# A change to a kernel

A Trainium2 kernel in raw Bass. Each change is traced through the code before it is run; then its result is given, and at the end why.

## The inputs

From the reference program:

~~~python
D_MODEL = 1024
BATCH = 1
SEQ = 1024
DEPTH = 2
DEC_BATCH = 1
DEC_SEQ = 32
PAST_LEN = 128
CHUNK = 64
N_META = 16
HEAD_DIM = 64
N_HEADS = 8
N_KV_HEADS = 2
N_GROUPS = N_HEADS // N_KV_HEADS
IDX_HEADS = 4
IDX_DIM = 64
ROT_DIM = HEAD_DIM // 4
ROPE_THETA = 500000.0
CONV_DIM = D_MODEL // 2
CONV_WIDTH = 3
D_FF = 4 * D_MODEL
TOPK_MAX = 256
Q_BLOCK = 128
EPS = 1e-6
Q_COLS = N_HEADS * HEAD_DIM
KV_COLS = N_KV_HEADS * HEAD_DIM
END_Q = Q_COLS
END_K = END_Q + KV_COLS
END_V = END_K + KV_COLS
END_IQ = END_V + IDX_HEADS * IDX_DIM
END_IK = END_IQ + IDX_DIM
END_IW = END_IK + IDX_HEADS
END_CB = END_IW + CONV_DIM
END_CC = END_CB + CONV_DIM
END_CX = END_CC + CONV_DIM
END_GA = END_CX + D_MODEL
D_IN = END_GA + D_MODEL
kernel_name = "hybrid_dsa_shortconv_stream_step"
_drawn_inputs = setup_inputs
def setup_inputs(seed: int = 0) -> dict:
    key = jax.random.key(seed)
    ks = jax.random.split(key, 16)
    f32 = jnp.float32
    def nrm(k, shape, scale):
        return jax.random.normal(k, shape, f32) * scale
    return {
        "x_prompt": nrm(ks[0], (BATCH, SEQ, D_MODEL), 1.0),
        "x_sample": nrm(ks[1], (DEC_BATCH, DEC_SEQ, D_MODEL), 1.0),
        "cache_k": nrm(ks[2], (DEPTH, DEC_BATCH, PAST_LEN, N_KV_HEADS, HEAD_DIM), 1.0),
        "cache_v": nrm(ks[3], (DEPTH, DEC_BATCH, PAST_LEN, N_KV_HEADS, HEAD_DIM), 1.0),
        "cache_kidx": nrm(ks[4], (DEPTH, DEC_BATCH, PAST_LEN, IDX_DIM), 1.0),
        "state_conv": nrm(ks[5], (DEPTH, DEC_BATCH, CONV_WIDTH - 1, CONV_DIM), 1.0),
        "meta_tokens": nrm(ks[6], (N_META, D_MODEL), 1.0),
        "norm_gains": 1.0 + nrm(ks[7], (DEPTH, 4, D_MODEL), 0.05),
        "w_in": nrm(ks[8], (DEPTH, D_MODEL, D_IN), D_MODEL ** -0.5),
        "conv_w": nrm(ks[9], (DEPTH, CONV_WIDTH, CONV_DIM), CONV_WIDTH ** -0.5),
        "w_attn_out": nrm(ks[10], (DEPTH, Q_COLS, D_MODEL), Q_COLS ** -0.5),
        "w_conv_out": nrm(ks[11], (DEPTH, CONV_DIM, D_MODEL), CONV_DIM ** -0.5),
        "w_o": nrm(ks[12], (DEPTH, D_MODEL, D_MODEL), D_MODEL ** -0.5),
        "w_up": nrm(ks[13], (DEPTH, D_MODEL, D_FF), D_MODEL ** -0.5),
        "w_down": nrm(ks[14], (DEPTH, D_FF, D_MODEL), D_FF ** -0.5),
    }
def setup_inputs(seed=0):
    import zlib
    import numpy as np
    out = dict(_drawn_inputs(seed))
    spreads = {}
    factors = {}
    for name, (base, spread) in spreads.items():
        noise = np.random.default_rng([zlib.crc32(name.encode()), seed]).standard_normal(out[name].shape)
        drawn = base * np.exp(spread * noise) if base else spread * noise
        out[name] = __import__('jax').numpy.asarray(drawn.astype(out[name].dtype))
    for name, factor in factors.items():
        out[name] = (out[name] * factor).astype(out[name].dtype)
    return out
~~~

## The kernel

This version passes the check below. Parts that the changes do not touch are left out, as marked.

~~~python
import numpy as np
import concourse.bass as bass
from concourse import mybir
from contextlib import ExitStack
F32, F32R, U32, BF16 = mybir.dt.float32, mybir.dt.float32r, mybir.dt.uint32, mybir.dt.bfloat16
I32 = mybir.dt.int32
ALU, ACT, AX = mybir.AluOpType, mybir.ActivationFunctionType, mybir.AxisListType
P = 128
D_MODEL, SEQ, DEPTH, DEC_SEQ, PAST = 1024, 1024, 2, 32, 128
CHUNK, N_META, HD, NH, NKV, NIDX, ROT = 64, 16, 64, 8, 2, 4, 16
CONV, D_FF, TOPK_P, TOPK_S, EPS = 512, 4096, 256, 40, 1e-6
GROUP = NH // NKV
KT = D_MODEL // P
META0, NEW0 = SEQ, SEQ + N_META
NTOK = SEQ + N_META + DEC_SEQ
T, NCH = 1074, 3
CW = T // NCH
PAST0, NKEY = NTOK, NTOK + PAST
SPECIAL = SEQ // P
MS = N_META + DEC_SEQ
ORDER = [SPECIAL] + list(range(SPECIAL))
ROWS = [P] * SPECIAL + [MS]
C_IK, C_K, C_V, C_IW = 768, 832, 960, 1088
QC, QG = 1092, 364
NROT = 15
NBLK = 18
# ... lines 27 to 35 left out
EXT = [N_META + P * (i + 1) for i in range(SPECIAL)] + [MS + PAST]
RANKED = [SPECIAL] + list(range(1, SPECIAL))
SC_OFF, MB_OFF = {}, {}
# ... lines 39 to 42 left out
SC_COLS = _o
# ... lines 44 to 47 left out
MB_COLS = _o
# ... lines 49 to 60 left out
def key_tiles(t):
    if t == SPECIAL:
        return [(0, META0, MS, SPECIAL), (MS, PAST0, PAST, SPECIAL + 1)]
    return [(N_META + P * j, P * j, P, j) for j in range(t + 1)] + [(0, META0, N_META, SPECIAL)]
def row_pieces(t):
    return pieces(t) if EXT[t] <= 1024 else [(0, 0, 512), (512, 512, 512)]
NGRP = 9 * NKV
ROW_UNITS = [(i, g) for i in range(NGRP) for g in range(0 if EXT[ORDER[i // NKV]] <= 1024 else -1, GROUP)]
# ... lines 69 to 74 stand in the diff
LAST = [NCH + (KT - 1) * (c + 1) - 1 for c in range(NCH)]
EVENTS = [(0, 0), (0, 1), (1, 0), (0, 2), (1, 1), (1, 2)]
SIDES = [2, 0, 1]
# ... lines 78 to 95 left out
def build(nc, d):
    ctx = ExitStack()
    with ctx:
        names = set()
        def sem(name):
            assert name not in names
            names.add(name)
            return ctx.enter_context(nc.semaphore(name))
# ... lines 104 to 109 left out
        def region(nbytes):
            o = top[0]
            top[0] = (o + nbytes + 31) // 32 * 32
            assert top[0] <= nc.sbuf_usable_end, top[0]
            return o
        def at(name, shape, dt, offset):
            return nc.alloc_sbuf_tensor_at(name, shape, dt, offset=offset)
        def own(name, shape, dt):
            return at(name, shape, dt, region(size(shape, dt)))
# ... lines 119 to 122 left out
        r_q = region(10 * 256 * 4 + 2 * NKEY * 4)
        r_w = region(4 * 1024 * 4)
        X = at("X", [P, KT, T], F32, r_x)
        SC = at("SC", [P, SC_COLS], F32, r_x)
        MB = at("MB", [P, MB_COLS], BF16, r_x + SC_COLS * 4)
        r_e = r_x + SC_COLS * 4 + MB_COLS * 2 + 32
# ... lines 129 to 131 left out
        GB = at("GB", [P, 2, T], F32, r_x + 2 * ROW)
        MA = at("MA", [P, T], F32, r_x + 4 * ROW)
        MBB = at("MBB", [P, T], F32, r_x + 5 * ROW)
        MM = at("MM", [P, 2, T], F32, r_x + 6 * ROW)
        def area(p, ra, rh):
            def put(name, shape, dt, offset):
# ... lines 138 to 144 stand in the diff
                    put("CU", [P, 1080], F32, ra),
                    put("CY", [P, T], F32, ra + 1080 * 4),
                    put("CB", [P, T], F32, ra + 1080 * 4 + ROW),
                    put("CC", [P, T], F32, ra + half),
                    put("GS", [P, 2, T], F32, ra + half + ROW),
                    put("WR", [P, KT - 1, 2, KT, P], F32R, ra),
                    put("SQC", [P, 3, CW], F32, rs),
                    put("SQD", [P, 2, CW], F32, rs + ROW),
                    put("DNC", [P, 2, 3, PIECE], F32, rs + ROW + 2880),
                    put("H", [P, 2, KT, T], F32R, rh),
                    put("HN", [P, KT, T], F32, rh + half),
                    put("KS", [P, 4, NKEY], F32R, rh),
# ... lines 157 to 162 stand in the diff
        PB = at("PB", [P, GROUP, LONG], F32, r_x)
# ... lines 164 to 170 stand in the diff
        RS = at("RS", [P, T], F32, r_q + 3 * ROW)
        W = at("W", [P, 2, 2, KT, P], F32R, r_w)
        ST = at("ST", [P, NBLK, P], F32R, r_w)
        SB = at("SB", [P, QC], F32, r_w + NBLK * P * 4)
        R0 = at("R0", [P, EXT[7]], F32, r_e)
        KH = at("KH", [P, 4, P], F32R, r_w + NBLK * P * 4 + 4384)
        assert NBLK * P * 4 + 4384 + 2048 <= 16384 and QC * 4 <= 4384 and EXT[7] <= QC
        r_m = r_x + SC_COLS * 4
        R1 = at("R1", [P, EXT[7]], F32, r_m)
        QH = at("QH", [P, NH, P], F32R, r_m + 4160)
        PR = at("PR", [P, 3, PAST], F32, r_q + 4 * NKV * HD * 4)
        assert 4160 + 4096 <= MB_COLS * 2 and 3 * PAST <= 4 * NKV * HD
# ... lines 183 to 198 stand in the diff
        for k, n in CONST_COLS.items():
            cst[k] = CST[:, _c:_c + n]
            _c += n
        SQRT = own("SQRT", [P, 1], F32)
        identr = own("identr", [P, P], F32R)
# ... lines 204 to 213 left out
        RDEN = own("RDEN", [P, 3 * GROUP], F32)
# ... lines 215 to 217 left out
        PS = ctx.enter_context(nc.psum_tensor("PS", [P, 8, 512], F32))
# ... lines 219 to 238 left out
        past_in, past_hi, past_lo = sem("past_in"), sem("past_hi"), sem("past_lo")
        past_stored = sem("past_stored")
        proj_done, sb_copied, roped, st_hi, st_lo = (
# ... lines 242 to 248 stand in the diff
        topk_step = sem("topk_step")
        gates_drained, gates_stored = sem("gates_drained"), [sem("gates_stored0"), sem("gates_stored1")]
        cc_drained, conv_drained, conv_step = sem("cc_drained"), sem("conv_drained"), sem("conv_step")
        conv_hi, conv_lo, conv_out = sem("conv_hi"), sem("conv_lo"), sem("conv_out")
# ... lines 253 to 259 stand in the diff
        gate_in = [sem("gate_in0"), sem("gate_in1")]
        half_done = sem("half_done")
        item_done, item_drained = sem("item_done"), sem("item_drained")
# ... lines 263 to 279 left out
        STEPS = [(a, kv, kt) for a in range(9) for kv in range(NKV) for kt in range(len(key_tiles(ORDER[a])))]
        NU = len(STEPS)
        ENDS = [u + 1 for u, (_, _, kt) in enumerate(STEPS) if u + 1 == NU or STEPS[u + 1][2] == 0]
# ... lines 283 to 308 left out
        def _(g_):
            g_.memset(ones[:], 1.0).then_inc(ones_made, 1)
            g_.wait_ge(ones_made, 1)
            g_.sem_inc(raw_split, 2)
            def split(hi, lo, raw, count):
                one = ones[:, 0:1].broadcast_to(list(raw.shape))
                g_.tensor_tensor(hi, raw, one, ALU.mult).then_inc(hi_split, 1)
                g_.wait_ge(hi_split, count)
                g_.tensor_tensor(lo, raw, hi.bitcast(F32), ALU.subtract).then_inc(raw_split, 1)
            def wq_lo(l, k):
                WQ = AREA[l][0]
                g_.wait_ge(wq_hi, l * KT + k + 1)
                g_.tensor_tensor(WQ[:, k, 1, :], RAW[:, k % 2, :], WQ[:, k, 0, :].bitcast(F32), ALU.subtract)\
                  .then_inc(raw_split, 1)
            def edge_add(l, i, j):
                n = (l * NCH + i) * KT + j
                g_.wait_ge(sqe_made, n + 1)
                if j == 0:
                    g_.wait_ge(sumc_done, edge_no(l, 0, i))
                    g_.tensor_tensor(S0[:, :], SQE[:, 0, :], ones[:, 0:1].broadcast_to([P, CW]), ALU.mult)\
                      .then_inc(sqe_added, 1)
                else:
                    g_.wait_ge(sqe_added, n)
                    g_.tensor_tensor(S0[:, :], SQE[:, j % 2, :], S0[:, :], ALU.add).then_inc(sqe_added, 1)
# ... lines 333 to 341 stand in the diff
                          RAW[:, s, 0:KT * P], l * NSLAB + s + 1)
                for s in range(2):
                    g_.wait_ge(turned, (l + 1) * 27)
                    if s == 1:
                        g_.wait_ge(idx_added, (l + 1) * 32)
                        g_.wait_ge(ks_stored, (l + 1) * 9 * 16)
                        g_.wait_ge(cache_out, (l + 1) * 9 * 16)
                    g_.wait_ge(raw_in[s], (l * (NRAW // 2) + KT // 2 + 2) * 16)
# ... lines 350 to 352 left out
                def split_slabs(g0, g1, other=0):
                    with g_.Fori(g0, g1) as g:
                        for s in range(2):
                            g_.wait_ge(raw_in[s], (l * (NRAW // 2) + KT // 2 + g + 1) * 16)
                            g_.wait_ge(slab_done, l * NDONE + g * 2 + s - 1 - other)
# ... lines 358 to 361 left out
                for j in range(KT + 2):
                    i = S_WO + j
                    g_.wait_ge(raw_in[i % 2], (l * (NRAW // 2) + KT // 2 + i // 2 + 1) * 16)
                    if j == 0:
                        g_.wait_ge(slab_done, l * NDONE + S_WO - 1)
                        hi, lo = W[:, 0, 0, :, :], W[:, 0, 1, :, :]
                    elif j < KT:
                        g_.wait_ge(slab_done, l * NDONE + S_WO)
                        hi, lo = WR[:, j - 1, 0, :, :], WR[:, j - 1, 1, :, :]
                    else:
                        g_.wait_ge(item_done, l * len(ITEMS) + NCH)
                        g_.wait_ge(slab_done, l * NDONE + S_WO)
                        hi, lo = W[:, j - KT, 0, :, :], W[:, j - KT, 1, :, :]
                    split(hi.rearrange("p k n -> p (k n)"), lo.rearrange("p k n -> p (k n)"),
                          RAW[:, i % 2, 0:KT * P], l * NSLAB + i + 1)
                for c in range(NCH):
                    for j in range(KT):
                        i = (l * NCH + c) * KT + j
                        ss = SS[:, c * CW:(c + 1) * CW]
                        g_.wait_ge(sqd_made, i + 1)
                        if j == 0:
                            g_.wait_ge(sumc_done, mid_no(l, EVENTS.index((0, c))) + 1)
# ... lines 384 to 389 left out
                for j in range(KT):
                    i = S_DOWN + j
                    g_.wait_ge(raw_in[i % 2], (l * (NRAW // 2) + KT // 2 + i // 2 + 1) * 16)
                    if j == 0:
                        g_.wait_ge(slab_done, (l + 1) * NDONE - 1)
                        hi, lo = W[:, 0, 0, :, :], W[:, 0, 1, :, :]
                    else:
                        g_.wait_ge(slab_done, (l + 1) * NDONE)
                        hi, lo = WD[:, j - 1, 0, :, :], WD[:, j - 1, 1, :, :]
# ... lines 399 to 409 left out
        def _(pe):
# ... lines 411 to 477 left out
            def edge_broadcast(l, w, i):
                pe.wait_ge(dnc_made, edge_no(l, w, i) + 1)
                for p, o in enumerate(PARTS):
                    last = nc.tensor.matmul(PS[:, edge_bank(w, i), o:o + PIECE], ones[0:PIECE, :], DND[0:PIECE, p, :],
                                            start=True, stop=True)
                last.then_inc(rsc_bcast, 1)
# ... lines 484 to 490 stand in the diff
                    t = ORDER[n]
                    m = ROWS[t]
# ... lines 493 to 508 left out
                    if KT - 1 in ks:
                        last.then_inc(proj_done, 1)
# ... lines 511 to 550 left out
                    proj(0, range(4, 8))
                proj(1, range(0, 4))
                edge_sums(l, 0, 2)
# ... lines 554 to 560 stand in the diff
                        if i == 0:
                            pe.wait_ge(sb_copied, (l + 1) * 9)
                        else:
# ... lines 564 to 616 left out
                for s in range(2):
                    slab_in(l, S_GATE + NGATE - 2 + s)
                    pe.wait_ge(gates_drained, (l + 1) * NGATE - 1 + s)
                    for k in range(KT):
                        last = slab_step(s, 3 - 3 * s, H, k, k == 0, k == KT - 1)
                        if s and k in (4, 5):
# ... lines 623 to 630 stand in the diff
                    m, k = ROWS[t], ROW_NO[i, g]
                    if kv == 0 and (i, g - 1) not in ROW_NO:
                        if a != 2 and a < 4:
                            pe.wait_ge(ks_in[a * 2 // 3], (l + 1) * 16)
                        pe.wait_ge(qs_in[a % 3], (l * 3 + a // 3 + 1) * 16)
                    if k >= 2:
                        before, q = ROW_UNITS[k - 2]
                        if q < 0:
                            pe.wait_ge(tail_masked, (l * NKV + before % NKV + 1) * GROUP)
                        else:
                            pe.wait_ge(masked, (l * NGRP + before) * GROUP + q + 1)
# ... lines 642 to 653 left out
                def turn_p(u):
                    a, kv, kt = STEPS[u]
                    t, i = ORDER[a], NKV * a + kv
# ... lines 657 to 666 stand in the diff
                def values(u):
                    a, kv, kt = STEPS[u]
# ... lines 669 to 681 stand in the diff
                turn_p(0)
# ... lines 683 to 689 stand in the diff
                    values(u)
                with pe.Fori(0, NMERGE // 2) as g:
                    for s in range(2):
                        pe.wait_ge(conv_lo, (l + 1) * 4)
                        pe.wait_ge(masked, (l + 1) * NGRP * GROUP)
# ... lines 695 to 829 left out
        def _(act):
            def copy(out, in_):
                return nc.scalar.activation(out, in_, ACT.Copy)
# ... lines 833 to 854 left out
            def h_rows(l, i, js):
                H, HN = AREA[l][12:14]
                for j in js:
                    act.wait_ge(hn_made, (l * NCH + i) * KT + j + 1)
                    copy(H[:, 0, j, side(i)], HN[:, j, side(i)]).then_inc(hq_hi, 1)
            def wq_high(l, ks):
                for k in ks:
                    act.wait_ge(raw_in[k % 2], (l * (NRAW // 2) + k // 2 + 1) * 16)
                    if l:
                        act.wait_ge(ditem_done, (l - 1) * len(DOWNS) + min(LAST[1] + 3 + k, len(DOWNS)))
                    copy(AREA[l][0][:, k, 0, :], RAW[:, k % 2, :]).then_inc(wq_hi, 1)
# ... lines 866 to 877 stand in the diff
            act.wait_ge(inputs_in, 16)
            copy(identr[:], cst["ident"][:]).then_inc(consts_ready, 1)
            for s_ in (gates_drained, up_drained):
# ... lines 881 to 894 left out
            wq_high(0, range(6, 8))
            h_rows(0, 1, range(KT))
# ... lines 897 to 903 stand in the diff
                        return
                    j = RANKED.index(t)
# ... lines 906 to 911 left out
                def copy_out(n):
                    if n >= 9:
                        return
                    m, nn = ROWS[ORDER[n]], l * 9 + n
                    act.wait_ge(proj_done, nn + 1)
                    if n:
# ... lines 918 to 924 stand in the diff
                    if n >= 9:
# ... lines 926 to 932 stand in the diff
                        return
                    t, m, nn = ORDER[n], ROWS[ORDER[n]], l * 9 + n
                    act.wait_ge(roped, nn + 1)
                    act.dma_start(d["kvi"][bass.ds(l, 1), t * P:t * P + m, :].rearrange("a m c -> (a m) c"),
                                  SB[0:m, C_IK:C_IW]).then_inc(cache_out, 16)
                    if n:
                        act.wait_ge(turned, l * 27 + 3 * n)
                    copy(ST[0:m, 0:12, 0:HD],
                         SB[0:m, 0:C_IK].rearrange("p (h c) -> p h c", c=HD)).then_inc(st_hi, 1)
                    for half in range(2):
                        copy(ST[0:m, 12:18:2, half * HD:(half + 1) * HD],
                             SB[0:m, C_IK:C_V].rearrange("p (h c) -> p h c", c=HD)).then_inc(st_hi, 1)
# ... lines 945 to 952 left out
                def cc_copy(j):
                    act.wait_ge(slab_done, l * NDONE + S_CONV + 3 * j + 1)
                    if j:
# ... lines 956 to 962 stand in the diff
                stage(0)
                h_rows(l, 2, range(KT))
# ... lines 965 to 967 left out
                for n, t in enumerate(ORDER):
                    m, nn = ROWS[t], l * 9 + n
# ... lines 970 to 973 left out
                    if n:
                        act.wait_ge(qs_stored, nn * 16)
                        act.wait_ge(ks_stored, nn * 16)
# ... lines 977 to 1000 left out
                def conv_hi_copy(j):
                    act.wait_ge(conv_drained, l * 8 + 2 * j + 2)
                    copy(A[:, 0, 4 + j, :], CB[:, :]).then_inc(conv_hi, 1)
# ... lines 1004 to 1010 left out
                def gate(g, s, rows):
# ... lines 1012 to 1016 left out
                    act.dma_start(rows, GS[:, s, :]).then_inc(gates_stored[s], 16)
# ... lines 1018 to 1021 left out
                def k_load(i):
                    cols = slice(KEY_PARTS[i][0], KEY_PARTS[i][1])
                    act.dma_start(KS[:, :, cols].bitcast(F32), d["ks_keep"][:, :, cols]).then_inc(ks_in[i], 16)
# ... lines 1025 to 1039 left out
                def o_hi_copy(i):
                    a, kv = divmod(i, NKV)
                    t, m = ORDER[a], ROWS[ORDER[a]]
                    act.wait_ge(o_made, (l * 18 + i + 1) * 2)
                    copy(A[:, 0, 2 * kv:2 * kv + 2, t * P:t * P + m], O2[:, i % 2, :, 0:m]).then_inc(o_hi, 1)
                def exponent(i, g):
                    t, c = ORDER[i // NKV], i % 3 * GROUP + g
                    m, row = ROWS[t], prob(PA, i, g)[0:ROWS[t], 0:EXT[t]]
# ... lines 1048 to 1056 stand in the diff
                    if kv == 0 and kt == 0 and 0 < a < 7:
                        q_load(a + 2)
                    act.wait_ge(turned_p, l * NU + u + 1)
                    if u >= 3:
# ... lines 1061 to 1074 stand in the diff
                                      .rearrange("a p c -> p (a c)")).then_inc(gate_in[s], 16)
                def merge_tile(g, s, more):
                    n = l * NMERGE + g * 2 + s
                    act.wait_ge(merge_step, n + 1)
                    copy(H[:, 0, bass.ds(g * 2 + s, 1), :].rearrange("p a n -> p (a n)"), MM[:, s, :])\
# ... lines 1080 to 1084 left out
                act.wait_ge(pv_done, (l + 1) * NU)
# ... lines 1086 to 1091 left out
                for s in range(2):
                    n = l * NMERGE + NMERGE - 2 + s
                    act.wait_ge(merge_step, n + 1)
                    copy(H[:, 0, NMERGE - 2 + s, :], MM[:, s, :]).then_inc(m_hi, 1)
                def wo_item(n):
# ... lines 1097 to 1100 left out
                    nc.scalar.activation(SQC[:, n % 3, :], PS[:, n % 6, 0:CW], ACT.Square).then_inc(sqc_made, 1)
                    copy(X[:, j, c * CW:(c + 1) * CW], PS[:, n % 6, 0:CW]).then_inc(item_drained, 1)
                def kept(ap, c):
                    return ap[:, :, c * CW:(c + 1) * CW]
                def mid_load(c):
                    act.dma_start(kept(HN, c), kept(d["x_keep"] if l else d["xT"], c)).then_inc(xt_mid, 16)
                def std_c(e):
                    mean_root(mid_no(l, e), PS[0:PIECE, 6, e * 3:e * 3 + 3])
                def rs_c(e):
                    c = EVENTS[e][1]
                    act.wait_ge(rsc_bcast, mid_no(l, e) + 1)
                    copy(RS[:, c * CW:(c + 1) * CW], PS[:, 7, 0:CW]).then_inc(rsc_copied, 1)
                def h2_rows(c, js):
                    for j in js:
# ... lines 1115 to 1117 left out
                        nc.scalar.activation(H[:, 0, j, cols], X[:, j, cols], ACT.Copy,
                                             scale=cst["gain"][:, l * 32 + 16 + j:l * 32 + 17 + j]).then_inc(h2_hi, 1)
# ... lines 1120 to 1235 left out
        def _(dve):
            V_ = nc.vector
            def newton(q, dn):
# ... lines 1239 to 1251 left out
                V_.tensor_tensor(dn, cst["ident"][0:PIECE, 0:PIECE].unsqueeze(1).broadcast_to([PIECE, 3, PIECE]),
                                 r.unsqueeze(2).broadcast_to([PIECE, 3, PIECE]), ALU.mult).then_inc(dnc_made, 1)
            def edge_newton(l, w, i):
                newton(edge_no(l, w, i), DND[0:PIECE, :, :])
            def edge_add(l, i, j):
# ... lines 1257 to 1262 left out
                else:
                    dve.wait_ge(sqe_added, n)
                    V_.tensor_tensor(S0[:, :], S0[:, :], SQE[:, j % 2, :], ALU.add).then_inc(sqe_added, 1)
            def edge_rows(l, i, js, add=False):
                ALO = AREA[l - 1][2]
                dve.wait_ge(rsc_bcast, edge_no(l, 3, i) + 1)
                dve.wait_ge(xt_edge, ((l - 1) * NCH + i + 1) * 16)
                for j in js:
                    x, n = X[:, j, side(i)], ((l - 1) * NCH + i) * KT + j
                    V_.scalar_tensor_tensor(x, x, cst["gain"][:, l * 32 - 8 + j:l * 32 - 7 + j], PS[:, 7, 0:CW],
                                            ALU.mult, ALU.mult).then_inc(edge_scaled, 1)
# ... lines 1274 to 1276 left out
                    V_.tensor_tensor(x, x, ALO[:, j, side(i)], ALU.add).then_inc(x_edge, 1)
# ... lines 1278 to 1280 left out
            def hn_rows(l, i, js):
                H, HN = AREA[l][12:14]
                dve.wait_ge(rsc_bcast, edge_no(l, 0, i) + 1)
                def lo(j):
                    dve.wait_ge(hq_hi, (l * NCH + i) * KT + j + 1)
                    V_.tensor_tensor(H[:, 1, j, side(i)], HN[:, j, side(i)], H[:, 0, j, side(i)].bitcast(F32),
                                     ALU.subtract).then_inc(hq_lo, 1)
                for j in js:
                    V_.scalar_tensor_tensor(HN[:, j, side(i)], X[:, j, side(i)], cst["gain"][:, l * 32 + j:l * 32 + j + 1],
                                            PS[:, 7 if i == 2 else 6, 0:CW], ALU.mult, ALU.mult).then_inc(hn_made, 1)
                    if j > 1:
                        lo(j - 2)
                if KT - 1 in js:
# ... lines 1294 to 1304 stand in the diff
                dve.wait_ge(sqc_made, l * len(ITEMS) + n + 1)
                if j == 0:
                    V_.tensor_copy(ss, SQC[:, n % 3, :]).then_inc(sqc_added, 1)
                else:
                    if n != NCH:
                        dve.wait_ge(sqc_added, l * len(ITEMS) + n)
                    V_.tensor_tensor(ss, ss, SQC[:, n % 3, :], ALU.add).then_inc(sqc_added, 1)
            def inv_rms_c(l, e):
                newton(mid_no(l, e), DNC[0:PIECE, e % 2, :, :])
            def mid_rows(l, c, js):
                cols = slice(c * CW, (c + 1) * CW)
                dve.wait_ge(rsc_copied, l * 6 + EVENTS.index((0, c)) + 1)
                dve.wait_ge(xt_mid, (l * NCH + c + 1) * 16)
                i = (l * NCH + c) * KT
                def lo(j):
                    dve.wait_ge(h2_hi, i + j + 1)
                    V_.scalar_tensor_tensor(H[:, 1, j, cols], X[:, j, cols],
                                            cst["gain"][:, l * 32 + 16 + j:l * 32 + 17 + j],
                                            H[:, 0, j, cols].bitcast(F32), ALU.mult, ALU.subtract).then_inc(h2_lo, 1)
                for j in js:
                    V_.scalar_tensor_tensor(X[:, j, cols], X[:, j, cols],
                                            cst["gain"][:, l * 32 + 8 + j:l * 32 + 9 + j],
                                            RS[:, cols], ALU.mult, ALU.mult).then_inc(mid_scaled, 1)
# ... lines 1328 to 1330 left out
                    V_.tensor_tensor(X[:, j, cols], X[:, j, cols], HN[:, j, cols], ALU.add).then_inc(x_mid, 1)
# ... lines 1332 to 1340 left out
            for i in range(NCH):
                for j in range(KT):
                    edge_add(0, i, j)
                if i < 2:
                    edge_newton(0, 0, i)
# ... lines 1346 to 1352 stand in the diff
                    t, m, nn = ORDER[n], ROWS[ORDER[n]], l * 9 + n
                    heads = SB[0:m, 0:NROT * HD].rearrange("p (h c) -> p h c", c=HD)
                    cos = cst["rcos"][0:m, t * ROT:(t + 1) * ROT].unsqueeze(1).broadcast_to([m, NROT, ROT])
                    sin = cst["rsin"][0:m, t * ROT:(t + 1) * ROT].unsqueeze(1).broadcast_to([m, NROT, ROT])
                    hr = ROT // 2
                    dve.wait_ge(sb_copied, nn + 1)
                    V_.tensor_tensor(RT[0:m, 0, :, :], heads[:, :, 0:ROT], cos, ALU.mult).then_inc(rope_step, 1)
                    V_.tensor_tensor(RT[0:m, 1, :, 0:hr], heads[:, :, hr:ROT], sin[:, :, 0:hr],
                                     ALU.mult).then_inc(rope_step, 1)
                    V_.tensor_tensor(RT[0:m, 1, :, hr:ROT], heads[:, :, 0:hr], sin[:, :, hr:ROT],
                                     ALU.mult).then_inc(rope_step, 1)
                    if n > 1:
                        dve.wait_ge(idx_added, l * 32 + 4 * max(n - 2, 1))
                    V_.tensor_copy(WI[0:m, n % 2, :], SB[0:m, C_IW:QC]).then_inc(wi_copied, 1)
                    dve.wait_ge(rope_step, (nn + 1) * 3)
                    V_.tensor_tensor(heads[:, :, 0:ROT], RT[0:m, 0, :, :], RT[0:m, 1, :, :],
                                     ALU.add).then_inc(roped, 1)
                def lo_parts(n):
                    if n >= 9:
                        return
                    m, nn = ROWS[ORDER[n]], l * 9 + n
                    dve.wait_ge(roped, nn + 1)
                    dve.wait_ge(st_hi, (nn + 1) * 3)
                    V_.tensor_tensor(ST[0:m, 0:12, HD:P], SB[0:m, 0:C_IK].rearrange("p (h c) -> p h c", c=HD),
                                     ST[0:m, 0:12, 0:HD].bitcast(F32), ALU.subtract).then_inc(st_lo, 1)
                    for half in range(2):
                        V_.tensor_tensor(ST[0:m, 13:18:2, half * HD:(half + 1) * HD],
                                         SB[0:m, C_IK:C_V].rearrange("p (h c) -> p h c", c=HD),
                                         ST[0:m, 12:18:2, 0:HD].bitcast(F32), ALU.subtract).then_inc(st_lo, 1)
                def add_scores(n, h):
# ... lines 1383 to 1386 left out
                    row = SC[0:m, SC_OFF[t]:SC_OFF[t] + EXT[t]]
# ... lines 1388 to 1462 left out
                def row(t):
# ... lines 1464 to 1469 left out
                def kth_large(t, n):
                    m, e, copy = ROWS[t], EXT[t], RANK
# ... lines 1472 to 1553 left out
                V_.memset(MB[:, MB_OFF[0]:MB_OFF[0] + EXT[0]], 0.0).then_inc(mask0, 1)
                dve.wait_ge(mask0, l * 2 + 1)
                V_.memset(MB[0:CHUNK, MB_OFF[0] + N_META + CHUNK:MB_OFF[0] + EXT[0]], -BIG).then_inc(mask0, 1)
# ... lines 1557 to 1560 left out
                def mask_row(i, g):
# ... lines 1562 to 1565 left out
                    if i >= 3:
                        dve.wait_ge(turned_p, l * NU + ENDS[i - 3])
# ... lines 1568 to 1576 left out
                    lo, start = EXT[t] - w, 3e38
                    if lo:
                        dve.wait_ge(tail_masked, (l * NKV + i % NKV) * GROUP + g + 1)
                        start = TAIL[0:m, g:g + 1]
                    V_.tensor_tensor_reduce(prob(PA, i, g)[0:m, lo:lo + w], flat[0:m, c0:c0 + w],
                                            MB[0:m, MB_OFF[t] + lo:MB_OFF[t] + lo + w], -HD ** -0.5, start,
                                            ALU.add, ALU.min, LEAST[0:m, c:c + 1]).then_inc(masked, 1)
                def normalise(i, g):
                    t, c, n = ORDER[i // NKV], i % 3 * GROUP + g, (l * NGRP + i) * GROUP + g + 1
# ... lines 1586 to 1603 stand in the diff
                    dve.wait_ge(o_hi, l * 18 + i + 1)
                    V_.tensor_tensor(A[:, 1, 2 * kv:2 * kv + 2, t * P:t * P + m], O2[:, i % 2, :, 0:m],
                                     A[:, 0, 2 * kv:2 * kv + 2, t * P:t * P + m].bitcast(F32),
                                     ALU.subtract).then_inc(o_lo, 1)
                for i, g in ROW_UNITS:
                    if i < 2:
                        mask_row(i, g)
                for g in range(GROUP):
                    normalise(0, g)
# ... lines 1613 to 1620 stand in the diff
                            outputs(i - 1)
                        if g == 2 and i > 1:
# ... lines 1623 to 1628 stand in the diff
                        n = l * NMERGE + g * 2 + s
                        dve.wait_ge(half_done, n + 1)
                        dve.wait_ge(gate_in[s], (l * 4 + g + 1) * 32)
                        V_.tensor_tensor(ch(MBB[:, :]), bank(3), ch(GB[:, s, :]), ALU.mult)\
# ... lines 1633 to 1638 left out
                        V_.tensor_tensor(MM[:, s, :], MA[:, :], MBB[:, :], ALU.add).then_inc(merge_step, 1)
                        dve.wait_ge(merge_step, n + 1)
                        dve.wait_ge(m_hi, n + 1)
                        V_.tensor_tensor(H[:, 1, bass.ds(g * 2 + s, 1), :].rearrange("p a n -> p (a n)"),
                                         MM[:, s, :],
                                         H[:, 0, bass.ds(g * 2 + s, 1), :].bitcast(F32)
                                         .rearrange("p a n -> p (a n)"), ALU.subtract).then_inc(m_lo, 1)
# ... lines 1646 to 1678 left out
                def down(b, j, s, first=False):
                    row_ = X[:, bass.ds(j, 1), :].rearrange("p a (c n) -> p (a c) n", c=NCH)
# ... lines 1681 to 1762 left out
def _arrays(x_prompt, x_sample, cache_k, cache_v, cache_kidx, state_conv, meta_tokens,
# ... lines 1764 to 1770 left out
    for l in range(DEPTH):
# ... lines 1772 to 1774 left out
        both = _slab(np.concatenate([w_attn_out[l], w_conv_out[l]], 0))
# ... lines 1776 to 1816 left out
~~~

## The check

Each version is built for the chip and then run in the instruction-level simulator with its race detector on. The run must end, and the outputs must be finite and agree with the reference within bounds. A version can fail by a data race, a semaphore race, a deadlock, NaN or inf, wrong values, a read of memory that it has not written, or a refusal by the build. The simulator fills memory that was never written with NaN and refuses most reads of bytes that still belong to an earlier tile. The race detector takes semaphore waits and drains, with what follows from them, as order. Queue order serves between TensorE's matmuls and transposes, except in the row-tile case below; on another engine it does not order a compute instruction's write after an earlier compute instruction's read, whatever the distance. It also counts as data races, when nothing orders them, two engines on one PSUM bank and 32-partition quadrant, reads included; two matmuls from different row tiles of one tiling mode into one bank and quadrant; and two Pool instructions in which different Q7 cores both read or both write the same 16 partitions, the cores being counted from each operand's start partition. A wait on an engine's compute instruction covers its earlier compute instructions. Most reads of SBUF or PSUM bytes last written under another tensor's name are refused, padding included.

## Change 1, to the kernel above

~~~diff
--- before.py
+++ after.py
@@ -69,6 +69,9 @@
 ROW_NO = {u: k for k, u in enumerate(ROW_UNITS)}
 NROW = len(ROW_UNITS)
 LONG = max(EXT)
+BY_ACT = (1, 2)
+def when(g, n):
+    return max(g, 0) * n // GROUP if n >= GROUP else min(max(g, 0), n - 1)
 PIECE = P - 8
 PARTS = (0, PIECE - 1, CW - PIECE)
 ITEMS = [(0, c) for c in range(NCH)] + [(j, c) for c in range(NCH) for j in range(1, KT)]
@@ -138,7 +141,7 @@
                 return at(name + str(p), shape, dt, offset)
             rs, rk, half = ra + 8192 * (KT - 1), rh + 16 * NKEY, KT * T * 4
             assert 2 * CW * 4 <= 2880 and 8192 * (KT - 1) + ROW + 2880 + 6 * PIECE * 4 <= 2 * KT * QC * 4
-            assert 16 * NKEY + 12288 + 2 * GROUP * LONG * 4 + 2048 <= 2 * half
+            assert 16 * NKEY + 12288 + 2 * GROUP * LONG * 4 + 4096 <= 2 * KT * QC * 4
             return (put("WQ", [P, KT, 2, QC], F32R, ra),
                     put("A", [P, 2, KT, T], F32R, ra),
                     put("ALO", [P, KT, T], F32, ra + half),
@@ -157,6 +160,7 @@
                     put("QS", [P, 3, NH, P], F32R, rk),
                     put("PA", [P, 2 * GROUP, LONG], F32, rk + 12288),
                     put("O2", [P, 2, 2, P], F32, rk + 12288 + 2 * GROUP * LONG * 4),
+                    put("OL", [P, GROUP * P], F32, rk + 12288 + 2 * GROUP * LONG * 4 + 2048),
                     put("WD", [P, KT - 1, 2, KT, P], F32R, rh),
                     [put("WE%d_" % i, [P, 2, KT, P], F32R, ra + i * half + (6 * T * 4 + 31) // 32 * 32) for i in range(2)])
         AREA = [area(0, r_a, r_h), area(1, r_h, r_a)]
@@ -164,7 +168,7 @@
         assert GROUP * LONG <= SC_COLS
         def prob(PA, i, g):
             return PA[:, i % 3 * GROUP + g, :] if i % 3 < 2 else PB[:, g, :]
-        V = at("V", [P, 10, NKV * HD], F32, r_q)
+        V = at("V", [P, 10, NKV, 2, HD], F32R, r_q)
         IK = at("IK", [P, 2, NKEY], F32R, r_q + 10 * 256 * 4)
         SQ = at("SQ", [P, 2, T], F32, r_q)
         SS = at("SS", [P, T], F32, r_q + 2 * ROW)
@@ -183,16 +187,21 @@
         PASS = at("PASS", [P, SC_COLS], BF16, r_q + 10 * 256 * 4)
         assert SC_COLS * 2 <= 2 * NKEY * 4
         RANK = at("RANK", [P, EXT[7]], F32, r_q + 10 * 256 * 4)
-        PT = at("PT", [P, 3, 512], F32, r_q + 10 * 256 * 4)
+        PT = at("PT", [P, 3, 512], F32R, r_q + 10 * 256 * 4)
+        PL = [at("PL%d" % i, [P, 512], F32R, o) for i, o in enumerate((r_e, r_e + 2048, r_q + 10 * 256 * 4 + 6144))]
+        assert 6144 + 2048 <= 2 * NKEY * 4 and 4096 <= QC * 4
         r_f = r_q + 10 * NKV * HD * 4
         SQE = at("SQE", [P, 2, CW], F32, r_f)
-        DND = at("DND", [P, 3, PIECE], F32, r_f + 2880)
+        VP = at("VP", [P, NKV * HD], F32, r_q + 4 * NKV * HD * 4 + 3 * PAST * 4)
         S0 = at("S0", [P, CW], F32, r_q + 10 * 256 * 4 + 2048)
         S3 = [at("S3%d" % i, [P, CW], F32, r_q + 10 * 256 * 4 + i * NKEY * 4) for i in range(2)]
-        assert 2880 + 3 * PIECE * 4 <= 10 * (256 - NKV * HD) * 4
+        assert 2048 + 3 * PAST * 4 + NKV * HD * 4 <= 4096 and r_f + 2 * CW * 4 <= r_q + 8 * 1024
         RAW = own("RAW", [P, 2, QC], F32)
         IQ = own("IQ", [P, 4, P], F32R)
-        RT = own("RT", [P, 2, NROT, ROT], F32)
+        r_rt = region(2 * NROT * ROT * 4)
+        RT = at("RT", [P, 2, NROT, ROT], F32, r_rt)
+        DND = at("DND", [P, 3, PIECE], F32, r_rt)
+        assert 3 * PIECE <= 2 * NROT * ROT
         WI = own("WI", [P, 2, NIDX], F32)
         CST = own("CST", [P, sum(CONST_COLS.values())], F32)
         cst, _c = {}, 0
@@ -242,7 +251,7 @@
             sem("proj_done"), sem("sb_copied"), sem("roped"), sem("st_hi"), sem("st_lo"))
         rope_step, wi_copied = sem("rope_step"), sem("wi_copied")
         cache_out = sem("cache_out")
-        v_put = sem("v_put")
+        v_put, v_lo = sem("v_put"), sem("v_lo")
         turned, turned_out = sem("turned"), sem("turned_out")
         qs_stored, ks_stored = sem("qs_stored"), sem("ks_stored")
         idx_done, idx_relu, idx_added = sem("idx_done"), sem("idx_relu"), sem("idx_added")
@@ -253,7 +262,9 @@
         conv_tap = sem("conv_tap")
         qs_in, ks_in = [sem("qs_in0"), sem("qs_in1"), sem("qs_in2")], [sem("ks_in%d" % i) for i in range(len(KEY_PARTS))]
         logit_done, masked, tail_masked = sem("logit_done"), sem("masked"), sem("tail_masked")
-        exp_done, rden_made, p_ready = sem("exp_done"), sem("rden_made"), sem("p_ready")
+        exp_done, rden_made = sem("exp_done"), sem("rden_made")
+        p_by_dve, p_by_act = sem("p_by_dve"), sem("p_by_act")
+        pl_made, ol_made = sem("pl_made"), sem("ol_made")
         turned_p, pt_made, pv_done = sem("turned_p"), sem("pt_made"), sem("pv_done")
         o_made, o_hi, o_lo = sem("o_made"), sem("o_hi"), sem("o_lo")
         pads_zero, mask0 = sem("pads_zero"), sem("mask0")
@@ -333,9 +344,19 @@
             for k in range(KT):
                 wq_lo(0, k)
             for l in range(DEPTH):
-                (WQ, A, ALO, CU, CY, CB, CC, GS, WR, SQC, SQD, DNC, H, HN, KS, QS, PA, O2, WD, WE) = AREA[l]
+                (WQ, A, ALO, CU, CY, CB, CC, GS, WR, SQC, SQD, DNC, H, HN, KS, QS, PA, O2, OL, WD, WE) = AREA[l]
+                def value_lo(n):
+                    m, t = ROWS[ORDER[n]], ORDER[n]
+                    g_.wait_ge(v_put, l * 9 + n + 1)
+                    g_.tensor_tensor(V[0:m, t, :, 1, :], SB[0:m, C_V:C_IW].rearrange("p (v c) -> p v c", v=NKV),
+                                     V[0:m, t, :, 0, :].bitcast(F32), ALU.subtract).then_inc(v_lo, 1)
+                for n in range(8):
+                    value_lo(n)
                 for s in range(2):
-                    g_.wait_ge(proj_done, (l + 1) * 9)
+                    if s == 0:
+                        g_.wait_ge(proj_done, (l + 1) * 9)
+                    else:
+                        value_lo(8)
                     g_.wait_ge(raw_in[s], (l * (NRAW // 2) + KT // 2 + 1) * 16)
                     split(WE[s][:, 0, :, :].rearrange("p k n -> p (k n)"),
                           WE[s][:, 1, :, :].rearrange("p k n -> p (k n)"),
@@ -484,7 +505,7 @@
             pe.wait_ge(consts_ready, 2)
             pe.wait_ge(ones_made, 1)
             for l in range(DEPTH):
-                (WQ, A, ALO, CU, CY, CB, CC, GS, WR, SQC, SQD, DNC, H, HN, KS, QS, PA, O2, WD, WE) = AREA[l]
+                (WQ, A, ALO, CU, CY, CB, CC, GS, WR, SQC, SQD, DNC, H, HN, KS, QS, PA, O2, OL, WD, WE) = AREA[l]
                 def proj(n, ks=range(KT)):
                     if n >= 9:
                         return
@@ -554,7 +575,7 @@
                 proj(1, range(4, 6))
                 edge_broadcast(l, 0, 2)
                 proj(1, range(6, 8))
-                pe.wait_ge(past_lo, (l + 1) * 2)
+                pe.wait_ge(past_lo, (l + 1) * 3)
                 def early(i, k0, k1):
                     if k0 == 0:
                         slab_in(l, S_CONV + i)
@@ -623,8 +644,7 @@
                             last.then_inc(half_h, 1)
                     last.then_inc(slab_done, 1)
                 pe.wait_ge(gates_drained, (l + 1) * NGATE + 2)
-                pe.wait_ge(v_put, (l + 1) * 9)
-                pe.wait_ge(past_in, (l + 1) * 32)
+                pe.wait_ge(v_lo, (l + 1) * 9)
                 def logits(i, g):
                     a, kv = divmod(i, NKV)
                     t = ORDER[a]
@@ -657,10 +677,13 @@
                     m = ROWS[t]
                     dst, _, w, _ = key_tiles(t)[kt]
                     if u >= 2:
-                        pe.wait_ge(pt_made, l * NU + u - 1)
+                        pe.wait_ge(pl_made, l * NU + u - 1)
                     for g in range(GROUP):
                         if kt == 0:
-                            pe.wait_ge(p_ready, (l * NGRP + i) * GROUP + g + 1)
+                            if g in BY_ACT:
+                                pe.wait_ge(p_by_act, (l * NGRP + i) * 2 + BY_ACT.index(g) + 1)
+                            else:
+                                pe.wait_ge(p_by_dve, (l * NGRP + i) * 2 + (g > 0) + 1)
                         last = nc.tensor.transpose(PS[0:w, 4 + u % 2, g * m:(g + 1) * m],
                                                    prob(PA, i, g)[0:m, dst:dst + w], cst["ident"][0:m, 0:m])
                     last.then_inc(turned_p, 1)
@@ -669,13 +692,15 @@
                     t = ORDER[a]
                     m = ROWS[t]
                     _, _, w, vt = key_tiles(t)[kt]
-                    pe.wait_ge(pt_made, l * NU + u + 1)
+                    pe.wait_ge(pl_made, l * NU + u + 1)
                     if kt == 0 and a > 0:
                         pe.wait_ge(o_made, (l * NGRP + NKV * (a - 1) + kv + 1) * 2)
-                    nc.tensor.matmul(PS[:, 6 + kv, 0:GROUP * m], V[0:w, vt, :],
-                                            PT[0:w, u % 3, 0:GROUP * m],
-                                     start=(kt == 0), stop=(kt == len(key_tiles(t)) - 1))\
-                        .then_inc(pv_done, 1)
+                    both = V[0:w, vt, kv, :, :].rearrange("p h c -> p (h c)")
+                    for x, p in enumerate((PT[0:w, u % 3, :], PL[u % 3][0:w, :])):
+                        last = nc.tensor.matmul(PS[:, 6 + kv, 0:GROUP * m], both, p[:, 0:GROUP * m],
+                                                start=(kt == 0 and x == 0),
+                                                stop=(x == 1 and kt == len(key_tiles(t)) - 1))
+                    last.then_inc(pv_done, 1)
                 for i, g in ROW_UNITS:
                     if i < 2:
                         logits(i, g)
@@ -683,7 +708,7 @@
                 for u, (a, kv, kt) in enumerate(STEPS):
                     i, n = NKV * a + kv, len(key_tiles(ORDER[a]))
                     for j, g in ROW_UNITS:
-                        if j == i + 2 and min(max(g, 0), n - 1) == kt:
+                        if j == i + 2 and when(g, n) == kt:
                             logits(j, g)
                     if u + 1 < NU:
                         turn_p(u + 1)
@@ -866,12 +891,13 @@
             def past(l):
                 if l:
                     act.wait_ge(a_lo, l * NFB * 8 + 2)
-                act.dma_start(V[:, 9, :], d["past_v"][l:l + 1].rearrange("a p x n -> p (a x n)")).then_inc(past_in, 16)
+                act.dma_start(VP[:, :], d["past_v"][l:l + 1].rearrange("a p x n -> p (a x n)")).then_inc(past_in, 16)
                 act.dma_start(PR[:, :, :], d["past_k"][l:l + 1].rearrange("a p x n -> p (a x) n")).then_inc(past_in, 16)
             def past_split(l):
                 act.wait_ge(past_in, (l + 1) * 32)
                 copy(IK[:, 0, PAST0:NKEY], PR[:, 0, :]).then_inc(past_hi, 1)
                 copy(KH[:, 0:4:2, :], PR[:, 1:3, :]).then_inc(past_hi, 1)
+                copy(V[:, 9, :, 0, :], VP[:, :].rearrange("p (v c) -> p v c", v=NKV)).then_inc(past_hi, 1)
             for i in range(NCH):
                 act.dma_start(X[:, :, side(i)], d["xT"][:, :, side(i)]).then_inc(x_in[i], 16)
             past(0)
@@ -897,7 +923,7 @@
             past_split(0)
             edge_squares(0, 2, range(KT))
             for l in range(DEPTH):
-                (WQ, A, ALO, CU, CY, CB, CC, GS, WR, SQC, SQD, DNC, H, HN, KS, QS, PA, O2, WD, WE) = AREA[l]
+                (WQ, A, ALO, CU, CY, CB, CC, GS, WR, SQC, SQD, DNC, H, HN, KS, QS, PA, O2, OL, WD, WE) = AREA[l]
                 def relu_scores(n, h):
                     m, t = ROWS[ORDER[n]], ORDER[n]
                     if t not in RANKED:
@@ -918,7 +944,7 @@
                         act.wait_ge(st_lo, nn * 3)
                         act.wait_ge(wi_copied, nn)
                         act.wait_ge(cache_out, nn * 16)
-                        act.wait_ge(v_put, nn)
+                        act.wait_ge(v_lo, nn)
                     copy(SB[0:m, :].rearrange("p (b c) -> p b c", b=3), PS[0:m, 0:3, 0:QG])\
                         .then_inc(sb_copied, 1)
                 def put_v(n):
@@ -926,7 +952,7 @@
                         return
                     t, m, nn = ORDER[n], ROWS[ORDER[n]], l * 9 + n
                     act.wait_ge(sb_copied, nn + 1)
-                    copy(V[0:m, t, :], SB[0:m, C_V:C_IW])\
+                    copy(V[0:m, t, :, 0, :], SB[0:m, C_V:C_IW].rearrange("p (v c) -> p v c", v=NKV))\
                         .then_inc(v_put, 1)
                 def stage(n):
                     if n >= 9:
@@ -956,7 +982,7 @@
                         act.wait_ge(conv_drained, l * 8 + 2 * j - 1)
                     copy(ch(CC[:, :]), bank(conv_bank(3 * j))).then_inc(cc_drained, 1)
                 copy_out(0)
-                act.wait_ge(past_lo, (l + 1) * 2)
+                act.wait_ge(past_lo, (l + 1) * 3)
                 act.dma_start(d["ks_keep"][:, :, PAST0:NKEY], KH[:, :, :].bitcast(F32)).then_inc(past_stored, 16)
                 put_v(0)
                 edge_root(l, 0, 2)
@@ -1048,9 +1074,24 @@
                     act.wait_ge(masked, (l * NGRP + i) * GROUP + g + 1)
                     nc.scalar.activation(row, row, ACT.Exp, bias=LEAST[0:m, c:c + 1], scale=-1.0,
                                          accum_out=DEN[0:m, c:c + 1]).then_inc(exp_done, 1)
+                def scale_row(i, g):
+                    t, c = ORDER[i // NKV], i % 3 * GROUP + g
+                    m, row = ROWS[t], prob(PA, i, g)[0:ROWS[t], 0:EXT[t]]
+                    act.wait_ge(rden_made, (l * NGRP + i) * GROUP + g + 1)
+                    nc.scalar.activation(row, row, ACT.Copy, scale=RDEN[0:m, c:c + 1]).then_inc(p_by_act, 1)
+                def rows(i, g):
+                    exponent(i, g)
+                    if g - 1 in BY_ACT:
+                        scale_row(i, g - 1)
+                def low_outputs(i):
+                    a, kv = divmod(i, NKV)
+                    m = ROWS[ORDER[a]]
+                    act.wait_ge(pv_done, l * NU + ENDS[i])
+                    if i:
+                        act.wait_ge(o_made, (l * NGRP + i) * 2)
+                    copy(OL[0:HD, 0:GROUP * m], PS[HD:P, 6 + kv, 0:GROUP * m]).then_inc(ol_made, 1)
                 for g in range(GROUP):
-                    exponent(0, g)
-                i = 0
+                    rows(0, g)
                 for u, (a, kv, kt) in enumerate(STEPS):
                     t, now = ORDER[a], NKV * a + kv
                     m, w, n = ROWS[t], key_tiles(t)[kt][2], len(key_tiles(t))
@@ -1061,14 +1102,15 @@
                         act.wait_ge(pv_done, l * NU + u - 2)
                     copy(PT[0:w, u % 3, 0:GROUP * m], PS[0:w, 4 + u % 2, 0:GROUP * m]).then_inc(pt_made, 1)
                     for g in range(GROUP):
-                        if now + 1 < NGRP and min(g, n - 1) == kt:
-                            exponent(now + 1, g)
-                    if i + 1 < len(ENDS) and u == ENDS[i + 1] + 1:
-                        o_hi_copy(i)
-                        i += 1
-                while i < 18:
-                    o_hi_copy(i)
-                    i += 1
+                        if now + 1 < NGRP and when(g, n) == kt:
+                            rows(now + 1, g)
+                    if now and kt == 0:
+                        low_outputs(now - 1)
+                    if now > 1 and kt == n - 1:
+                        o_hi_copy(now - 2)
+                low_outputs(NGRP - 1)
+                o_hi_copy(NGRP - 2)
+                o_hi_copy(NGRP - 1)
                 def gate_load(i, s):
                     for buf, i0 in ((GA, 0), (GB, 8)):
                         act.dma_start(buf[:, s, :], d["gates"][bass.ds(i0 + i, 1), :, :]
@@ -1294,11 +1336,13 @@
                     lo(KT - 2)
                     lo(KT - 1)
             def past_low(l):
-                dve.wait_ge(past_hi, (l + 1) * 2)
+                dve.wait_ge(past_hi, (l + 1) * 3)
                 V_.tensor_tensor(IK[:, 1, PAST0:NKEY], PR[:, 0, :], IK[:, 0, PAST0:NKEY].bitcast(F32),
                                  ALU.subtract).then_inc(past_lo, 1)
                 V_.tensor_tensor(KH[:, 1:4:2, :], PR[:, 1:3, :], KH[:, 0:4:2, :].bitcast(F32),
                                  ALU.subtract).then_inc(past_lo, 1)
+                V_.tensor_tensor(V[:, 9, :, 1, :], VP[:, :].rearrange("p (v c) -> p v c", v=NKV),
+                                 V[:, 9, :, 0, :].bitcast(F32), ALU.subtract).then_inc(past_lo, 1)
             def add_item(l, n):
                 j, c = ITEMS[n]
                 ss = SS[:, c * CW:(c + 1) * CW]
@@ -1346,7 +1390,7 @@
                     hn_rows(0, i, range(KT))
             past_low(0)
             for l in range(DEPTH):
-                (WQ, A, ALO, CU, CY, CB, CC, GS, WR, SQC, SQD, DNC, H, HN, KS, QS, PA, O2, WD, WE) = AREA[l]
+                (WQ, A, ALO, CU, CY, CB, CC, GS, WR, SQC, SQD, DNC, H, HN, KS, QS, PA, O2, OL, WD, WE) = AREA[l]
                 def rotate(n):
                     if n >= 9:
                         return
@@ -1586,18 +1630,25 @@
                     m, row_ = ROWS[t], prob(PA, i, g)[0:ROWS[t], 0:EXT[t]]
                     dve.wait_ge(exp_done, n)
                     V_.reciprocal(RDEN[0:m, c:c + 1], DEN[0:m, c:c + 1]).then_inc(rden_made, 1)
-                    dve.wait_ge(rden_made, n)
-                    V_.tensor_scalar(row_, row_, RDEN[0:m, c:c + 1], None, ALU.mult).then_inc(p_ready, 1)
+                    if g not in BY_ACT:
+                        dve.wait_ge(rden_made, n)
+                        V_.tensor_scalar(row_, row_, RDEN[0:m, c:c + 1], None, ALU.mult).then_inc(p_by_dve, 1)
+                def low_half(u):
+                    a, kv, kt = STEPS[u]
+                    m, w = ROWS[ORDER[a]], key_tiles(ORDER[a])[kt][2]
+                    dve.wait_ge(pt_made, l * NU + u + 1)
+                    V_.tensor_tensor(PL[u % 3][0:w, 0:GROUP * m], PS[0:w, 4 + u % 2, 0:GROUP * m],
+                                     PT[0:w, u % 3, 0:GROUP * m].bitcast(F32), ALU.subtract).then_inc(pl_made, 1)
                 def outputs(i):
                     a, kv = divmod(i, NKV)
                     m = ROWS[ORDER[a]]
-                    dve.wait_ge(pv_done, l * NU + ENDS[i])
+                    dve.wait_ge(ol_made, l * NGRP + i + 1)
                     if i > 1:
                         dve.wait_ge(o_lo, l * 18 + i - 1)
                     for odd in range(2):
-                        o = PS[kv * HD:(kv + 1) * HD, 6 + kv, 0:GROUP * m].rearrange("p (g o m) -> p g o m", o=2, m=m)
-                        V_.tensor_copy(O2[odd * HD:(odd + 1) * HD, i % 2, :, 0:m], o[:, :, odd, :])\
-                            .then_inc(o_made, 1)
+                        hi, lo = (x.rearrange("p (g o m) -> p g o m", o=2, m=m)[:, :, odd, :]
+                                  for x in (PS[0:HD, 6 + kv, 0:GROUP * m], OL[0:HD, 0:GROUP * m]))
+                        V_.tensor_tensor(O2[odd * HD:(odd + 1) * HD, i % 2, :, 0:m], hi, lo, ALU.add).then_inc(o_made, 1)
                 def o_lo_part(i):
                     a, kv = divmod(i, NKV)
                     t, m = ORDER[a], ROWS[ORDER[a]]
@@ -1613,8 +1664,11 @@
                 dve.wait_ge(gates_stored[0], (l + 1) * 8 * 16 + 16)
                 dve.wait_ge(gates_stored[1], (l + 1) * 8 * 16 + 16)
                 V_.memset(A[:, :, 0:4, NTOK:T].bitcast(F32), 0.0).then_inc(pads_zero, 1)
-                for i in range(NGRP + 1):
+                for u, (a, kv, kt) in enumerate(STEPS):
+                    i, n = NKV * a + kv, len(key_tiles(ORDER[a]))
                     for g in range(-1, GROUP):
+                        if when(g, n) != kt:
+                            continue
                         if (i + 2, g) in ROW_NO:
                             mask_row(i + 2, g)
                         if g == 0 and i:
@@ -1623,6 +1677,9 @@
                             o_lo_part(i - 2)
                         if g >= 0 and i + 1 < NGRP:
                             normalise(i + 1, g)
+                    low_half(u)
+                outputs(NGRP - 1)
+                o_lo_part(NGRP - 2)
                 o_lo_part(9 * NKV - 1)
                 with dve.Fori(0, NMERGE // 2) as g:
                     for s in range(2):
~~~

### Trace

1. Hunks in order.
   - `BY_ACT = (1, 2)` and `when(g, n)` are added as schedule helpers.
   - `area` gains `OL` at `rk + 12288 + 2*GROUP*LONG*4 + 2048`, with a new bound.
   - `V` becomes F32R `[P,10,NKV,2,HD]`, and `PT` becomes F32R. `PL` (three tiles) and `VP` are new. `DND` moves onto `RT`'s bytes.
   - Semaphores: `v_lo`, `p_by_dve`, `p_by_act`, `pl_made` and `ol_made` are new; `p_ready` goes.
   - Pool: `value_lo(n)` writes the low half of `V`.
   - PE: `past_lo` is awaited at 3 per layer; `logits` is issued by `when`; `turn_p` and `values` wait on `pl_made`; `values` issues two matmuls into bank 6+kv.
   - ACT: a third `past_hi` copy, `copy_out` waiting on `v_lo`, and `scale_row`, `rows`, `low_outputs` and a moved `o_hi_copy`.
   - DVE: a third `past_lo` op, a shorter `normalise`, `low_half`, `outputs` reading `OL`, and a loop that runs over `STEPS`.

2. Space. `V` is 10·2·2·64·4 = 10240 B, exactly up to `IK` at `r_q + 10240`. `OL` ends at 19200 + 12288 + 33280 + 4096 = 68864 B from `rh`. `WQ`, 2·8·1092·4 = 69888 B, is put at either region's base, so both regions hold `OL`. `PL0` and `PL1` take 4096 B at `r_e`, where `R0` already takes 1040·4 = 4160 B. `PL2` ends 8192 B into the 9600 B of `IK`. All fit.

3. Who fills the new names? `VP` lies at 3584..4096 of `r_q`, directly after `PR` (2048..3584), and is loaded by the DMA in `past`. `past_split` reads it after `past_in`, and `past_low` reads it after `past_hi` reaches 3. ACT waits on `past_lo` at 3 before `put_v(0)`, so no later `V` tile lands on `PR` or `VP` early. `V[:, 9]` gets its high half from ACT and its low half from DVE.

4. Can `SB` be overwritten under Pool? `value_lo` waits `v_put`, reads `SB` and raises `v_lo`; `copy_out(n)` waits `v_lo` at nn. For n = 8 it needs `value_lo(0..7)`, which Pool issues ahead of its `proj_done` wait. `value_lo(8)` follows one WE split that needs proj 8 and its raw slab. No cycle appears there.

5. Does `DND` on `RT` race? If `rotate(0)` precedes the third edge's newton, `rotate(1)` waits `sb_copied`, hence a `proj_done` whose matmuls follow `edge_broadcast(l, 0, 2)`. The DVE lines placing that newton are left out, so the point stays open and cannot carry the verdict.

6. Values. `both` is [w,128] F32R against 512 F32R columns at most; the first of the two matmuls starts the bank, with one group per bank. Rows 0..63 hold the high product and rows 64..127 the low product. `low_outputs` copies the latter to `OL[0:HD]`, and DVE adds them with one PSUM and one SBUF input. DVE reads the bank only after `ol_made`, and PE restarts it only after `o_made`. The Trainium skill's PSUM page makes overlapping engine accesses to one bank and quadrant an error; these waits separate them.

7. `low_half(u)` reads bank 4+u%2 after `pt_made`, and `turn_p(u)` waits `pl_made` ≥ u−1, so `low_half(u-2)` has finished. `PL[u%3]` is rewritten only after ACT's `pv_done` ≥ u−2, when `values(u-3)` is complete. Both reuses close.

8. Counts. `p_by_dve` rises for g = 0 and 3, awaited as +1 and +2; `p_by_act` rises for g = 1 and 2, awaited through `BY_ACT.index(g) + 1`. `RDEN` column c is rewritten three groups later, after an `exp_done` from an ACT instruction that follows the old scale. Consistent.

9. Progress, early trips. `ORDER` starts with SPECIAL (two key tiles), then t = 0 (two tiles). For n = 2, `when` gives 0 for g ≤ 0 and 1 for g = 1, 2, 3. At group i = 0, kt = 1, DVE does mask and normalise for g = 1, 2, 3. ACT does `rows(1,1)`; then `rows(1,2)`, which is exponent 2 followed by scale 1; then `rows(1,3)`, which is exponent 3 followed by scale 2. Each scale needs an earlier `rden_made`, and DVE gives it after `exp_done`. Neither `o_lo_part` nor `o_hi_copy` runs while i ≤ 1. Groups 0 and 1 pass; `outputs(0)` at i = 1, kt = 0 meets `low_outputs(0)` from the same ACT step.

10. Group i = 2 (a = 1, kv = 0, n = 2), kt = 1, layer 0. Does ACT's order agree with DVE's?
   - DVE, g = 1: `mask_row(4,1)`, then `normalise(3,1)`, which brings `rden_made` to 3·4+2 = 14.
   - DVE, g = 2: `mask_row(4,2)`, then, since `if g == 2 and i > 1:` holds, `o_lo_part(0)`, whose wait is `dve.wait_ge(o_hi, l * 18 + i + 1)`, so `o_hi` ≥ 1. Only after it comes `normalise(3,2)`, which would make `rden_made` 15.
   - ACT: PT copy, `rows(3,1)`, then `rows(3,2)` (exponent 2, scale 1 at `rden_made` ≥ 14, which is met). `rows(3,3)` runs exponent 3 (its mask exists since the previous group) and then `scale_row(3,2)`, waiting `rden_made` ≥ 15.
   - `o_hi_copy(0)` stands after the whole g loop, under `if now > 1 and kt == n - 1`. This is its first call.

11. Does another line break the circle? `o_hi` is raised in `o_hi_copy` only, as far as printed, and that function ran for no earlier group: `now > 1` first holds here. `rden_made` is raised only in `normalise`, in DVE queue order. So DVE waits for `o_hi` from ACT, whose copy is queued behind `scale_row(3,2)`; ACT waits for `rden_made` 15 from DVE, whose reciprocal is queued behind that wait. The Trainium skill's PSUM page describes ScalarE and VectorE queues as strict FIFO, so neither can pass its blocked instruction.

12. A middle group, n = 4: DVE's wait falls at kt = `when(2,4)` = 2. ACT proceeds to kt = 3, where `when(3,4)` = 3 puts `scale_row(i+1,2)` ahead of `o_hi_copy(i-2)`: the same circle. The last group has no `normalise` or `rows`, but the run never gets there.

13. Weighing: the storage moves and the bank ordering mostly close, and the `DND` overlay depends on unseen lines. The crossed waits in group 2 of layer 0 occur on every schedule, since both sides are fixed queue order. The forecast is a hang, with ACT and DVE blocked on each other and PE starved behind them.

Verdict before the run: it deadlocks (chance of passing: 3 in 100).

### Result

The version deadlocked.

~~~text
DeadlockException: Deadlock detected!
simulate(): machine quiescent with 34 timeline(s) still parked — deadlock:
  core 0 I-15599: parked on SemWait { wait: SyncWait { sync_type: semaphore, id: 168, ant_name: Some("rden_made"), wait_mode: sem_ge_imm, wait_value: Some(15), wait_reg: None }, receive_overhead_ns: 8 }
  core 0 I-19404: parked on SemWait { wait: SyncWait { sync_type: semaphore, id: 177, ant_name: Some("o_hi"), wait_mode: sem_ge_imm, wait_value: Some(1), wait_reg: None }, receive_overhead_ns: 7 }
  core 0 I-23410: parked on SemWait { wait: SyncWait { sync_type: semaphore, id: 109, ant_name: Some("raw_split"), wait_mode: sem_ge_reg, wait_value: None, wait_reg: Some("SP_tmp_176") }, receive_overhead_ns: 0 }
  core 0 I-327: parked on SemWait { wait: SyncWait { sync_type: semaphore, id: 110, ant_name: Some("slab_done"), wait_mode: sem_ge_reg, wait_value: None, wait_reg: Some("Pool_tmp_324") }, receive_overhead_ns: 35 }
  core 0 I-3351: parked on SemWait { wait: SyncWait { sync_type: semaphore, id: 170, ant_name: Some("p_by_act"), wait_mode: sem_ge_imm, wait_value: Some(8), wait_reg: None }, receive_overhead_ns: 29 }
[cut]
~~~

## Trying a fix

Steps 10 and 11 found it: `rden_made` 15 parks ACT, `o_hi` 1 parks DVE, and `p_by_act` 8 is PE at `turn_p` of group 3. The repair can queue `o_hi_copy(now - 2)` before the scales of later steps; `kt == 0`, after `low_outputs`, also cures step 12.

~~~diff
--- before.py
+++ after.py
@@ -1107,5 +1107,5 @@
                     if now and kt == 0:
                         low_outputs(now - 1)
-                    if now > 1 and kt == n - 1:
+                    if now > 1 and kt == 0:
                         o_hi_copy(now - 2)
                 low_outputs(NGRP - 1)
~~~

At kt = 0 ACT runs only `rows(now + 1, 0)`, which scales nothing, before the copy. Its `o_made` count comes from `outputs(now - 2)`, one group earlier, and `low_outputs(now - 1)` already awaits it. DVE reaches `o_lo_part` at kt 1 or later. Counts and space stay unchanged. The remaining risk is a fault the hang hid: `DND` on `RT`, a reuse of `VP`, `PL` or `OL` bytes in left-out lines, or values. Chance of passing: 80 in 100.

The patched version passed the check.

The run confirms that the hang is gone and that no second fault hid behind it in the simulator; the patched version was not run on a chip. The patch cures the fault: it only moves one call, adds no wait and gives up no part of the change. The forecast's "ACT runs only `rows(now + 1, 0)`" is false: the `PT` copy and `low_outputs(now - 1)` also precede the copy, and so does `q_load` where `kv == 0` and `0 < a < 7`. None of them waits on `rden_made`.

## Why change 1 failed

The rule is that an in-order queue may not hold the increment another engine awaits behind its own wait for an increment that stands, in the other queue, behind that engine's wait. Between the two engines alone, a wait for something the other engine queues earlier is harmless. The rule follows from the queues being strict FIFO, which the Trainium skill's PSUM page states for ScalarE and VectorE.

Before the change ACT's group loop scaled no rows. Its exponents waited on masks, and its `PT` copies waited, through PE, on scaled rows, and DVE made both a group earlier, so a late `o_hi_copy` was harmless. A chip would hang too, since neither semaphore can rise (not run).

The trace in hindsight. Steps 10 and 11 decided it, and they hold; step 12 rightly carried the same circle to a group of four key tiles. With seven or more tiles the circle would pass through PE: ACT's `PT` copy waits on `turned_p`, PE's `turn_p` on `pl_made`, and that `low_half` stands behind DVE's wait for `o_hi`. So the last group, with nine tiles, would hang as well, although it has no `normalise` or `rows`, which step 12 does not say. Step 5, on `DND` over `RT`, rested on left-out lines and said so; the deadlock did not settle it, but the patched version keeps that overlay and met no race in the simulator. Step 11 claimed the sole raiser of `o_hi` only as far as printed, and the parked wait agrees. PE's parked wait bears out the starved PE of step 13.

To carry over. When work moves from one in-order engine to another and adds a wait back on the first, list for each loop step what each queue has ahead of every cross-wait, and check that following each wait to its increment, and that increment to the waits queued ahead of it, never leads back to the start, through a third engine included.
